# A change to a kernel

A Trainium2 kernel in raw Bass. Each change is traced through the code before it is run; then its result is given, and at the end why.

## The inputs

From the reference program:

~~~python
D_MODEL = 1024
BATCH = 1
SEQ = 256
DEPTH = 1
CHUNK = 64
Q_BLOCK = 128
RMS_EPS = 1e-6
ROPE_THETA = 10000.0
MAX_STREAM_OFFSET_CHUNKS = 512
DA_HEADS = 8
DA_HEAD_DIM = 64
DA_QK_WIDTH = DA_HEADS * 2 * DA_HEAD_DIM
DA_V_DIM = 2 * DA_HEAD_DIM
DA_V_WIDTH = DA_HEADS * DA_V_DIM
MLA_HEADS = 8
MLA_Q_RANK = 384
MLA_KV_RANK = 256
MLA_NOPE_DIM = 128
MLA_ROPE_DIM = 64
MLA_V_DIM = 128
MLA_QK_DIM = MLA_NOPE_DIM + MLA_ROPE_DIM
MLA_V_WIDTH = MLA_HEADS * MLA_V_DIM
IN_SPLITS = (DA_QK_WIDTH, DA_QK_WIDTH, DA_V_WIDTH, MLA_Q_RANK, MLA_KV_RANK, MLA_ROPE_DIM,
             D_MODEL, D_MODEL)
IN_COLS = sum(IN_SPLITS)
D_FF = ((8 * D_MODEL // 3 + 255) // 256) * 256
RET_HEADS = 8
RET_QK_DIM = 64
RET_V_DIM = 128
DSA_HEADS = 8
DSA_HEAD_DIM = 64
DSA_KV_LATENT = 128
IDX_HEADS = 8
IDX_DIM = 64
IDX_TOPK = 256
N_BUCKETS = 32
MAX_DISTANCE = 128
N_GROUPS = 4
EXPERTS_PER_GROUP = 4
N_EXPERTS = N_GROUPS * EXPERTS_PER_GROUP
EXPERT_FF = 256
EXPERT_TOPK = 2
MOE_BLOCK = 4096
def setup_inputs(seed=0):
    out = dict(first_inputs(seed))
    for name, value in second_inputs(seed + 1).items():
        if name != "x":
            out[name + "_2"] = value
    return out
def setup_inputs(seed=0):
    import zlib
    import numpy as np
    out = dict(_drawn_inputs(seed))
    spreads = {}
    factors = {'q_a_norm': 6.802,
     'kv_a_norm': 4.676,
     'b_ada_2': 8.0,
     'norm_mix_g_2': 5.597,
     'ret_gn_g_2': 8.0,
     'dsa_kv_norm_g_2': 8.0,
     'rel_bias_2': 6.849,
     'b_gate_2': 8.0,
     'norm_ffn_g_2': 5.275,
     'b_group_router_2': 8.0,
     'b_expert_router_2': 8.0}
    for name, (base, spread) in spreads.items():
        noise = np.random.default_rng([zlib.crc32(name.encode()), seed]).standard_normal(out[name].shape)
        drawn = base * np.exp(spread * noise) if base else spread * noise
        out[name] = __import__('jax').numpy.asarray(drawn.astype(out[name].dtype))
    for name, factor in factors.items():
        out[name] = (out[name] * factor).astype(out[name].dtype)
    return out
~~~

## The kernel

This version passes the check below. Parts that the changes do not touch are left out, as marked.

~~~python
from contextlib import ExitStack
import numpy as np
import concourse.bass as bass
from concourse import mybir
F32 = mybir.dt.float32
F32R = mybir.dt.float32r
I32 = mybir.dt.int32
ALU = mybir.AluOpType
ACT = mybir.ActivationFunctionType
AX = mybir.AxisListType
P = 128
D = 1024
S = 256
NT = S // P
DK = D // P
CHUNK = 64
HEADS = 8
W = 512
# ... lines 19 to 29 left out
MLA_QK = NOPE + ROPE
# ... lines 31 to 35 left out
N_EXP = 16
# ... lines 37 to 39 left out
RQ, RK, RV, RG, DQ, DKV, IQ, IK, IW = 0, 512, 1024, 2048, 3072, 3584, 3712, 4224, 4288
# ... lines 41 to 45 left out
SC_W = P + S
TWO_PI_PARTS = (6.28125, 0.0019350051879882812, 3.01991598819e-07)
ROUND = 12582912.0
SM_DA, SM_CQ, SM_CKV, SM_LT, SM_B, SM_END = 0, 128, 512, 768, 896, 916
# ... lines 50 to 60 left out
RET_FILL = [1] * 9
# ... lines 62 to 105 left out
def plan_blocks():
    order = [(f"in{n}", DK, "act") for n in (0, 1, 2, 3, 6, 7, 4, 5)]
    order += [(f"uq{n}", QR // P, "act") for n in range(3)]
    order += [(f"in{n}", DK, "act") for n in range(8, 12)]
    order += [(f"ukv{n}", KVR // P, "act") for n in range(4)]
# ... lines 111 to 117 stand in the diff
    blocks, number, unit, count = {}, 0, 0, {"act": 0, "dve": 0}
    names = []
# ... lines 120 to 132 left out
    order = [(f"x1.{g}", "dve") for g in range(4)]
# ... lines 134 to 174 left out
    for number, (name, engine) in enumerate(order):
# ... lines 176 to 179 left out
BLOCKS, BLOCK_NAMES, N_UNITS = plan_blocks()
TURNS, TURN_NAMES = plan_turns()
# ... lines 182 to 247 left out
class Counted:
    def __init__(self, engine, done):
        self.engine, self.done, self.n = engine, done, 0
# ... lines 251 to 253 left out
    def mark(self, instruction):
        self.n += 1
        instruction.then_inc(self.done, 1)
    def wait(self):
        self.engine.wait_ge(self.done, self.n)
def two_blocks(nc, ins, consts, one_hot_d, small_d, lambda_d, router_d, rel_rows, out):
    ctx = ExitStack()
    with ctx:
        homes = {}
        def sb(name, shape, dt=F32):
            homes[name] = -(-nc.sbuf_base // 32) * 32
            return ctx.enter_context(nc.sbuf_tensor(name, shape, dt))
# ... lines 266 to 269 left out
        def sem(name):
            return ctx.enter_context(nc.semaphore(name))
        c_col = sb("c_col", [P, DK])
        ones = sb("ones", [P, 1])
# ... lines 274 to 288 left out
        rows = sb("rows", [P, 4, D])
# ... lines 290 to 292 left out
        probs_t = sb("probs_t", [P, 2, SC_W])
        idk_t = sb("idk_t", [P, 2 * S])
        act_junk = idk_t[:, :].bitcast(mybir.dt.bfloat16)
        tmp = sb("tmp", [P, 2, W])
        router_parts = sb("router_parts", [P, DK, 40], F32R)
        router_hi, router_lo = router_parts[:, :, 0:20], router_parts[:, :, 20:40]
        trig = sb("trig", [P, 4, NT, 32])
        router = sb("router", [P, DK, 20])
        cst = sb("cst", [P, C_END])
# ... lines 302 to 309 stand in the diff
        lin = psum("lin", [P, 4, W])
        turn = psum("turn", [P, 2, W])
        sco = psum("sco", [P, 2, W])
        ident = cst[:, C_ID:C_ID + P]
# ... lines 314 to 334 left out
        qr_t = [va[0][:, g * S:(g + 1) * S] for g in range(HEADS // 2)]
        gate1 = mod[:, 2 * D:6 * D].rearrange("p (t n) -> p t n", t=NT)
# ... lines 337 to 342 stand in the diff
        sel_mask = zz[:, 0, IQ:IQ + SC_W]
        rel_b = [zz[:, h // 4, h % 4 * S:(h % 4 + 1) * S] for h in range(HEADS)]
        early_slots = [rows[:, r, :] for r in (0, 2, 3)]
        ada_slots = [carve(5632 + n * D, D)[0] for n in range(4)]
        mod_hi = arena_r[:, 9728:9728 + 4 * D].rearrange("p (g n) -> p g n", g=4)
# ... lines 348 to 410 left out
        for name, width, eps, n, tokens in JOBS:
# ... lines 412 to 434 left out
        evac = {"act": sem("blocks_evacuated_by_act"), "dve": sem("blocks_evacuated_by_dve")}
        turned = sem("turn_bank_filled")
        freed = {"act": sem("turn_bank_freed_by_act"), "dve": sem("turn_bank_freed_by_dve")}
        turn_hi = sem("turned_hi_ready")
        consts_in = sem("constants_landed")
        x_in = [sem(f"x_rows{t}_landed") for t in range(NT)]
        rows_in = [sem(f"rows{r}_landed") for r in range(3)]
# ... lines 442 to 447 left out
        shift_summed = sem("shift_and_scale_summed")
# ... lines 449 to 454 stand in the diff
        tables_in = sem("tables_landed")
        ident_in = sem("identity_landed")
        gain_turned = sem("first_gains_turned")
        gain_ready = sem("first_gains_in_columns")
        one_hot_in = sem("bucket_choice_landed")
        rows_used = sem("gaproducts_used")
# ... lines 461 to 464 left out
        tanh_ready = sem("gates_tanh_ready")
# ... lines 466 to 488 left out
        ret_scored = sem("retention_scores_ready")
        decay = sem("retention_decays_ready")
        decayed = sem("decayed_scores_ready")
        idx_scored = sem("index_scores_ready")
        relud = sem("index_scores_rectified")
# ... lines 494 to 582 left out
        def _(sp):
# ... lines 584 to 681 left out
            def load_experts():
# ... lines 683 to 697 left out
                for p in range(1, N_EXP):
                    if p + 1 == WORK.index(SMALL[0][0]):
                        sp.wait_ge(bases_ready, 2)
                    if p + 1 < N_EXP:
# ... lines 702 to 710 stand in the diff
            with sp.Fori(1, 2) as i:
                for j in range(2):
                    load("in0", i * (2 * W) + j * W, i * 8, BLOCKS["in0"][1] + 4 * j, True)
            def load_early(n):
                if n == 0:
                    sp.wait_ge(rows_used, 1)
# ... lines 717 to 729 left out
            sp.dma_start(rows[:, 1, :], row_source("ln_mix_post")).then_inc(rows_in[1], 16)
            load("wo0")
            sp.wait_ge(ada_done, 2 * DK)
            sp.dma_start(rows[:, 2, :], row_source("ln_ffn_pre")).then_inc(rows_in[2], 16)
            sp.dma_start(rows[:, 3, :], row_source("ln_ffn_post")).then_inc(rows_in[2], 16)
            load("wo1")
            load_mlp("FFN", N_FFN)
            with sp.Fori(0, 3) as i:
                for j in range(2):
# ... lines 739 to 747 stand in the diff
            sp.dma_start(rows[:, 0, :], row_source("norm_ffn_g_2")).then_inc(rows_in[0], 16)
# ... lines 749 to 755 stand in the diff
            load_gate_up(0, 0, (1,))
            load("xo0", parts=(2, 3))
# ... lines 758 to 779 left out
        def _(pool):
            step = Counted(pool, pool_step)
            step(pool.memset(st("neg_half"), -0.5))
            pool.memset(ones[:, :], 1.0).then_inc(mod_clear, 1)
# ... lines 784 to 786 left out
            def bias_row(c):
                pool.dma_start(mod[0:1, c], ins["b_ada_2"][:, c]).then_inc(bias_in, 16)
# ... lines 789 to 798 left out
            pool.dma_start(probs[:, 1, 0, 0:S], bass.AP(lambda_d.tensor, 0, [[0, P], [1, S]])).then_inc(consts_in, 16)
            pool.dma_start(small[:, :], bass.AP(small_d.tensor, 0, [[0, P], [1, SM_END]])).then_inc(consts_in, 16)
            pool.dma_start(rel_bias[:, :], ins["rel_bias_2"]).then_inc(consts_in, 16)
            pool.dma_start(probs_t[0:BUCKETS, 0, :], one_hot_d).then_inc(one_hot_in, 16)
            pool.dma_start(kv_up[:, :], ins["w_dsa_kv_up_2"][0]).then_inc(consts_in, 16)
# ... lines 804 to 806 left out
            def norm_job(name):
                number, at, width, eps, n, n_act, n_dve, tokens = jobs[name]
# ... lines 809 to 880 left out
            pool.wait_ge(rows_used, 3)
            pool.dma_start(rows[:, 0, :], row_source("norm_mix_g_2")).then_inc(pool_rows_in[0], 16)
            pool.dma_start(rows[:, 1, :], row_source("ret_gn_g_2")).then_inc(pool_rows_in[1], 16)
# ... lines 884 to 892 left out
            for n in range(2):
                pool.wait_ge(evac["act"], BLOCKS["jn0"][4] + n)
                for t in range(NT):
                    rotate(pool, step, tmp, zz[:, t, n * W:(n + 1) * W].rearrange("p (g a n) -> p g a n", g=8, a=2),
                           cst[:, C_COS2 + 32 * t:C_COS2 + 32 * t + 32], cst[:, C_SIN2 + 32 * t:C_SIN2 + 32 * t + 32],
# ... lines 898 to 903 stand in the diff
                tiles = bass.AP(rel_rows.tensor, a * 4 * REL_W + P - 1,
                                [[rel_row - 1, P], [REL_W, 4], [1, S]])
                pool.dma_start(zz[:, a, 0:4 * S].rearrange("p (h n) -> p h n", h=4), tiles).then_inc(rel_in, 16)
            def biased_mask(h):
# ... lines 908 to 911 left out
                pool.tensor_tensor(b[:, P:SC_W], rel_b[h], sel_mask[:, P:SC_W], ALU.add).then_inc(bm_ready, 1)
# ... lines 913 to 934 left out
            def last_gained(t, c, added):
                pool.wait_ge(x_ready, 3 * NT + added)
                pool.tensor_tensor(xn[:, t, c], x[:, t, c], rows[:, 1, c], ALU.mult).then_inc(fin_gained, 1)
            pool.wait_ge(rows_in[1], 32)
# ... lines 939 to 944 left out
        def _(act):
# ... lines 946 to 976 left out
            def fill(n, until=None):
                end = unit_at[0] + n if until is None else BLOCKS[until][1] + BLOCKS[until][2]
                while unit_at[0] < end:
# ... lines 980 to 990 stand in the diff
                    split_to(unit_at[0] + LEAD + 1)
                    unit_at[0] += 1
                    ended += [name for name in BLOCK_NAMES if sum(BLOCKS[name][1:3]) == unit_at[0]]
                return ended
            def evacuate(name):
                number, u0, units, _, _ = BLOCKS[name]
                act.wait_ge(used, u0 + units)
                bank = 2 * (number % 2)
                kind = name.rstrip("0123456789")
                n = int(name[len(kind):])
                if name in ("jn6", "jn7"):
# ... lines 1002 to 1004 left out
                    i.then_inc(evac["act"], 1)
                    return
                if name in TURNED_HEADS:
                    for j in range(2):
# ... lines 1009 to 1013 left out
                        i = act.activation(dst, lin[:, bank + j, :], ACT.Copy,
                                           scale=MLA_QK ** -0.5 if kind == "uq" else 1.0)
                    i.then_inc(evac["act"], 1)
                    return
                if name == "jn8":
                    for t in range(NT):
                        act.activation(zz[:, t, DKV:DKV + P], lin[:, bank + t, 0:P], ACT.Copy)
                        i = act.activation(zz[:, t, IN2_W - P:IN2_W], lin[:, bank + t, P:2 * P], ACT.Copy)
# ... lines 1022 to 1028 stand in the diff
                    elif kind == "in" and n < 6:
                        i = act.activation(qkv[:, t, n * W:(n + 1) * W], lin[:, bank + t, :], ACT.Copy,
                                           scale=rstd("x1", t))
                    elif kind == "in":
                        c, w = (n - 6) * W, IN1[n][1]
                        i = act.activation(lat[:, t, c:c + w], lin[:, bank + t, 0:w], ACT.Copy, scale=rstd("x1", t))
                    elif kind == "ukv":
                        i = act.activation(v1[t][:, (n - 2) * W:(n - 1) * W], lin[:, bank + t, :], ACT.Copy)
                    elif kind == "uq":
                        i = act.activation(q_rope[:, t, :], lin[:, bank + t, :], ACT.Copy)
                    else:
# ... lines 1040 to 1050 stand in the diff
                def pair(i, looped):
                    for j in range(2):
# ... lines 1053 to 1060 left out
                        bank = 2 * ((number + j) % 2)
# ... lines 1062 to 1064 left out
                        e.then_inc(evac["act"], 1)
# ... lines 1066 to 1084 left out
            def turned_copy(name, targets):
# ... lines 1086 to 1088 left out
                i.then_inc(freed["act"], 1)
# ... lines 1090 to 1168 left out
            def shift_copied(n0, n1):
                for n in range(n0, n1):
                    act.wait_ge(shift_summed, n + 1)
                    act.activation(mod[:, n * W:(n + 1) * W], sco[:, n % 2, :], ACT.Copy).then_inc(shift_out, 1)
# ... lines 1173 to 1200 left out
            scale = MLA_QK ** -0.5
# ... lines 1202 to 1264 left out
            wo_rooted(1)
            act.activation(st("route", 30, 1), st("neg_half", 0, 1), ACT.Silu)
# ... lines 1267 to 1277 stand in the diff
                    act.activation(act_s[:, t, :], lin[:, t, 0:EW], ACT.Silu, scale=scale(t)).then_inc(silud, 1)
            def mlp(name, label, n, scale=lambda t: 1.0):
# ... lines 1280 to 1282 left out
                for t in range(NT):
                    act.wait_ge(rstd_ready, jobs[f"x2.{t}"][0] + 1)
                    if t == 0:
                        act.wait_ge(ffn_first, 1)
                    else:
# ... lines 1288 to 1298 stand in the diff
                    act.wait_ge(turned, turn0 + e + 1 + shift_e)
                    act.activation(b_hi[:, 0:2, :], turn[:, 0, :].rearrange("p (k n) -> p k n", k=2), ACT.Copy)\
                        .then_inc(turn_hi, 1)
                    for j in range(1 if last else 6):
                        if j == 3:
                            silu_step(scale, u + 4, shift)
# ... lines 1305 to 1333 left out
            def u_rooted(label, t, number):
# ... lines 1335 to 1337 left out
                act.activation(rstd(label, t), ss(name, 1), ACT.Sqrt, scale=1.0 / D, bias=ss(name, 0)).then_inc(u_root, 1)
# ... lines 1339 to 1372 left out
            act.activation(mod[:, 10 * W:11 * W], sco[:, 0, :], ACT.Copy).then_inc(early_out, 1)
            block_loop("jn0", 3, zz)
            fill(0, "jn8")
            act.wait_ge(evac["act"], BLOCKS["jn8"][4])
# ... lines 1377 to 1382 left out
            turned_copy("rt2", [(rt_t[:, 2, :], bank_of("rt2"), 1.0)])
            fill(1)
            b = bank_of("lat")[:, 0:S].rearrange("p (t n) -> p t n", t=NT)
            turned_copy("lat", [(zz[:, :, DKV:DKV + 64], b[:, :, 0:64], 1.0),
                                (zz[:, :, DKV + 64:DKV + 128], b[:, :, 0:64], 1.0),
                                (probs_t[:, :, 0:64], zz[:, :, IK:IK + 64], 1.0),
                                (probs_t[:, :, 64:128], zz[:, :, IK:IK + 64], 1.0),
# ... lines 1390 to 1395 stand in the diff
            def gate_rows(t):
                if t:
                    act.wait_ge(gated_half, t)
                act.activation(tmp.rearrange("p a n -> p (a n)"), zz[:, t, RG:RG + D], ACT.Tanh, scale=0.5)\
                   .then_inc(tanh_ready, 1)
            for i in range(HEADS):
# ... lines 1402 to 1404 left out
                act.activation(probs[:, i % 2, 0, :], sco[:, i % 2, 0:SC_W], ACT.Relu).then_inc(relud, 1)
# ... lines 1406 to 1409 left out
            def ret_scale(n):
                act.wait_ge(mean_ready, n + 1)
                act.wait_ge(turned, TURNS[f"rto{n}"][0] + 1)
                b = bank_of(f"rto{n}")
                for t in range(NT):
                    i = act.activation(zz[:, t, RV + n * P:RV + (n + 1) * P], b[:, P * t:P * t + P], ACT.Identity,
                                       scale=rstd(f"ret{n}", t), bias=ss(f"ret{n}", 2 * t))
                i.then_inc(freed["act"], 1)
                act.wait_ge(freed["act"], TURNS[f"rto{n}"][2])
                act.nop().then_inc(ret_scaled, 1)
            for i in range(HEADS + 2):
                if i < HEADS:
                    if i < 2:
                        act.wait_ge(idx_acc, HEADS)
                    else:
                        act.wait_ge(decayed, i - 1)
# ... lines 1426 to 1432 left out
            for i in range(HEADS + 2):
                if i < 2:
# ... lines 1435 to 1437 left out
                    else:
# ... lines 1439 to 1443 left out
                        turned_hi("re.3", a_hi, 6, 2)
# ... lines 1445 to 1452 stand in the diff
                    probs_out(f"dsp{i - 1}", i - 1, "dso")
# ... lines 1454 to 1550 left out
            def y_first_gated(t):
# ... lines 1552 to 1556 left out
                for n in range(2):
                    act.activation(y_first[t][:, n * W:(n + 1) * W], y_bank[t][n], ACT.Copy,
                                   scale=st("gates", N_EXP * t, 1)).then_inc(y_first_out, 1)
# ... lines 1560 to 1604 left out
            for t in range(NT):
# ... lines 1606 to 1609 left out
                act.activation(xn[:, t, 0:W], xn[:, t, 0:W], ACT.Copy, scale=rstd("fin", t)).then_inc(fin_scaled, 1)
        @block.vector
        def _(dve):
# ... lines 1613 to 1639 left out
            def fill(n, until=None):
                end = unit_at[0] + n if until is None else BLOCKS[until][1] + BLOCKS[until][2]
                while unit_at[0] < end:
                    split_to(unit_at[0] + LEAD + 1)
                    unit_at[0] += 1
                    for name in BLOCK_NAMES:
                        if BLOCKS[name][1] + BLOCKS[name][2] == unit_at[0] and BLOCKS[name][3] == "dve":
                            evacuate(name)
            def evacuate(name):
                number, u0, units, _, _ = BLOCKS[name]
                dve.wait_ge(used, u0 + units)
                bank = 2 * (number % 2)
                kind = name.rstrip("0123456789")
# ... lines 1653 to 1668 stand in the diff
                    i.then_inc(done, 1)
                elif kind in ("pb", "do"):
                    gate = gate1 if kind == "pb" else gate2
                    for t in range(NT):
                        merge_rows(name, gate, t)
                        if name == "pb0" and t == 0:
                            split_to(unit_at[0] + LEAD + 1)
                    dve.nop().then_inc(done, 1)
                elif kind == "wo":
                    pass
                else:
                    for t in range(NT):
                        gated_rows(n, t, done if t == NT - 1 else None)
# ... lines 1682 to 1687 left out
            def merge_last(name, gate, label, next_block, count):
# ... lines 1689 to 1698 left out
                dve.nop().then_inc(evac["dve"], 1)
                unit_at[0] = u_next
            def gated_rows(n, t, done):
                c = slice(n * W, (n + 1) * W)
                bank = 2 * (BLOCKS[f"xo{n}"][0] % 2)
                dve.wait_ge(freed["act"], TURNS["ad5"][2])
# ... lines 1705 to 1709 left out
                else:
                    i.then_inc(done, 1)
# ... lines 1712 to 1761 left out
            def row_maxima(n, comps):
                dve.wait_ge(scored, n + 1)
                b = slice(0, 2) if comps == 2 else slice(n % 2, n % 2 + 1)
                late = sco[0:CHUNK, b, :].rearrange("p j (b c) -> p j b c", c=S)[:, :, :, CHUNK:P]
# ... lines 1766 to 2049 left out
            def modulation_low(g0):
                for g in (g0 + 2, g0 + 3):
                    dve.wait_ge(mod_rounded, g - 1)
                    dve.tensor_tensor(mod_r[:, g, :], mod[:, g * D:(g + 1) * D], mod_hi[:, g - 2, :].bitcast(F32),
                                      ALU.subtract).then_inc(mod_split, 1)
# ... lines 2055 to 2075 left out
            dve.nop().then_inc(rows_used, 1)
# ... lines 2077 to 2086 left out
            def gate_rows(t):
                dve.wait_ge(tanh_ready, t + 1)
                dve.wait_ge(pool_rows_in[1], 16)
                g = zz[:, t, RG:RG + D]
                step(dve.scalar_tensor_tensor(out=g, in0=tmp.rearrange("p a n -> p (a n)"), scalar=1.0, in1=g,
                                              op0=ALU.add, op1=ALU.mult))
                dve.nop().then_inc(gated_half, 1)
                step(dve.scalar_tensor_tensor(out=g, in0=g, scalar=0.5, in1=rows[:, 1, :], op0=ALU.mult,
# ... lines 2095 to 2100 stand in the diff
                for t in range(NT):
                    c = slice(0, P) if t == 0 else slice(P, SC_W)
                    w = zz[:, t, IW + i:IW + i + 1]
# ... lines 2104 to 2132 left out
            def ret_out(n):
                dve.wait_ge(ret_scaled, n + 1)
                v = zz[:, :, RV + n * P:RV + (n + 1) * P]
                dve.tensor_tensor(v, v, zz[:, :, RG + n * P:RG + (n + 1) * P], ALU.mult).then_inc(ret_done, 1)
            def ret_stats(n):
                dve.wait_ge(turned, TURNS[f"rto{n}"][0] + 1)
# ... lines 2139 to 2148 left out
            for i in range(HEADS):
                dve.wait_ge(ret_scored, i + 1)
                dve.wait_ge(decay, i + 1)
                dve.scalar_tensor_tensor(out=probs_t[:, i % 2, :], in0=sco[:, i % 2, 0:SC_W],
                                         scalar=64 ** -0.5, in1=probs[:, i % 2, 0, :], op0=ALU.mult,
                                         op1=ALU.mult).then_inc(decayed, 1)
# ... lines 2155 to 2187 left out
            for i in range(1, HEADS + 2):
# ... lines 2189 to 2191 left out
                    fill(DSA_FILL[i - 1])
                if i == HEADS:
# ... lines 2194 to 2201 stand in the diff
                    if h == HEADS - 1:
                        early_split(0)
# ... lines 2204 to 2206 left out
                    dve.tensor_tensor(b_lo[r, h // 2, :], bank_of(f"dso{h}")[r, 0:S],
                                      b_hi[r, h // 2, :].bitcast(F32), ALU.subtract).then_inc(freed["dve"], 1)
# ... lines 2209 to 2217 left out
            dve.nop().then_inc(evac["dve"], 1)
# ... lines 2219 to 2221 left out
            dve.nop().then_inc(evac["dve"], 1)
            split_to(u_next + 4)
            dve.wait_ge(rows_in[0], 32)
# ... lines 2225 to 2229 left out
            halves = (slice(0, W), slice(W, D))
# ... lines 2231 to 2243 left out
            dve.nop().then_inc(evac["dve"], 1)
# ... lines 2245 to 2300 left out
            bias = small[:, SM_B:SM_B + 20]
# ... lines 2302 to 2386 left out
            def expert_hidden(p):
                tokens = NT if dense(p) else 1
# ... lines 2389 to 2415 left out
            gate_in = per(st("gates"), N_EXP)
# ... lines 2417 to 2456 left out
            for p in range(1, N_EXP - 1):
                u = gate_up_unit(p + 1) + AHEAD
                expert_lo(p)
                late = p + 2 < N_EXP and dense(p + 1) and not dense(p)
# ... lines 2461 to 2488 left out
            halves = (slice(0, W), slice(W, D))
# ... lines 2490 to 2508 left out
        def _(pe):
# ... lines 2510 to 2520 left out
            def left(name):
                kind = name.rstrip("0123456789")
# ... lines 2523 to 2559 left out
            def product_unit(name, part, shift=0, first=None, tokens=(0, 1)):
# ... lines 2561 to 2575 left out
                wh = w_hi[:, u % NSLOT, :].rearrange("p (k n) -> p k n", k=UK)
                wl = w_lo[:, u % NSLOT, :].rearrange("p (k n) -> p k n", k=UK)
# ... lines 2578 to 2583 stand in the diff
                                  wh[:, k, 0:width], wl[:, k, 0:width], start, stop)
                if 1 in tokens:
# ... lines 2586 to 2592 left out
            def unit_high(name, part, t):
                bank, hi, lo, wh, wl, u, nk_all = unit_operands(name, part)
# ... lines 2595 to 2598 left out
            def unit_rest(name, part, t):
                bank, hi, lo, wh, wl, u, nk_all = unit_operands(name, part)
# ... lines 2601 to 2659 left out
            def fill(n, until=None):
                end = unit_at[0] + n if until is None else BLOCKS[until][1] + BLOCKS[until][2]
                while unit_at[0] < end:
                    for name in BLOCK_NAMES:
                        _, u0, units, _, _ = BLOCKS[name]
                        if u0 <= unit_at[0] < u0 + units:
                            if unit_at[0] == u0:
                                bank_free(name)
                            product_unit(name, unit_at[0] - u0)
                    unit_at[0] += 1
# ... lines 2670 to 2702 left out
            def turn_block(label, t, source, ready, count):
                if label == "x1":
                    pe.wait_ge(x_in[t], 16)
# ... lines 2706 to 2713 left out
            def pairs_freed(name):
                _, engine, count = TURNS[name]
                pe.wait_ge(freed[engine], count)
# ... lines 2717 to 2720 left out
            def weigh(name, p, v, width):
                b = turn_bank(name)
                pe.matmul(b[:, 0:width], p[:, 0:P], v[0], start=True, stop=True)
                pe.matmul(b[:, width:2 * width], p[:, P:2 * P], v[0], start=True, stop=False)
                pe.matmul(b[:, width:2 * width], p[:, 2 * P:3 * P], v[1], start=False, stop=True).then_inc(turned, 1)
# ... lines 2726 to 2729 left out
            def shift_sums(n0, n1):
                pe.wait_ge(ada_done, 2 * DK)
                for n in range(n0, n1):
                    if n >= 2:
                        pe.wait_ge(shift_out, n - 1)
                    pe.matmul(sco[:, n % 2, :], ones[:, :].broadcast_to([P, P]), mod[:, n * W:(n + 1) * W],
                              start=True, stop=True).then_inc(shift_summed, 1)
            def column_sums(bank, n):
                g, c = n // 2, slice(n % 2 * W, (n % 2 + 1) * W)
                pe.wait_ge(mod_split, g - 1)
                every = ones_r[:, :].broadcast_to([P, P])
                pe.matmul(bank, every, mod_hi[:, g - 2, c], start=True, stop=False)
                return pe.matmul(bank, every, mod_r[:, g, c], start=False, stop=True)
            def keep_clock(n):
# ... lines 2744 to 2756 stand in the diff
            pe.wait_ge(one_hot_in, 16)
            pe.wait_ge(consts_in, 96)
            b = turn_bank("bv")
            pe.matmul(b[0:HEADS, 0:SC_W], rel_bias[:, :], probs_t[0:BUCKETS, 0, :], start=True, stop=True)\
# ... lines 2761 to 2774 left out
            for i in range(HEADS + 2):
# ... lines 2776 to 2782 left out
                if i < HEADS:
                    pe.wait_ge(freed["act"], TURNS[f"qk{i}"][2])
# ... lines 2785 to 2796 left out
                if i >= 2:
                    h = i - 2
                    pe.wait_ge(freed["act"], TURNS[f"dap{h}"][2])
                    if h == 0:
                        pe.wait_ge(evac["act"], BLOCKS["in5"][4])
# ... lines 2802 to 2823 left out
            for i in range(HEADS + 2):
# ... lines 2825 to 2841 left out
                if i >= 2:
                    h = i - 2
                    pe.wait_ge(freed["act"], TURNS[f"mp{h}"][2])
# ... lines 2845 to 2856 left out
            def mlp(name, label, n, rows_label):
# ... lines 2858 to 2871 left out
                def first_gate_up(u):
                    for t in range(NT):
                        dst = lin[:, t, :].rearrange("p (a n) -> p a n", a=2)
                        c = slice(t * P, (t + 1) * P)
                        for half in range(2):
# ... lines 2877 to 2889 left out
                                i = pe.matmul(dst, a_lo[:, kt, c], rh, start=False, stop=kt == DK - 1)
                            if t == 1:
# ... lines 2892 to 2900 stand in the diff
                    pe.wait_ge(hi_ready, u + 2)
                    for n_ in range(2):
# ... lines 2903 to 2906 left out
                    pe.wait_ge(freed["dve"], freed0 + e)
# ... lines 2908 to 2932 left out
                def down(e, u, first=False, shift=0, shift_e=0):
                    pe.wait_ge(freed["dve"], freed0 + e + shift_e)
                    for k in range(2):
                        pe.wait_ge(lo_ready, u + k + 1 + shift)
                        s = (u + k) % NSLOT
                        for n_ in range(2):
                            wc = slice(n_ * W, (n_ + 1) * W)
                            for t in range(NT):
                                c = slice(t * P, (t + 1) * P)
                                i = three(y_bank[t][n_], b_hi[:, k, c], b_lo[:, k, c], w_hi[:, s, wc], w_lo[:, s, wc],
# ... lines 2943 to 2949 stand in the diff
                gate_up(u)
# ... lines 2951 to 2973 left out
            def banks_free(last):
                for engine in ("act", "dve"):
                    done = [BLOCKS[n][4] for n in BLOCK_NAMES if BLOCKS[n][3] == engine
                            and BLOCKS[n][1] <= BLOCKS[last][1]]
                    pe.wait_ge(evac[engine], max(done))
                    pe.wait_ge(freed[engine], max(TURNS[n][2] for n in TURN_NAMES[:turn_at[0] - 2]
# ... lines 2980 to 2994 left out
            column_sums(sco[:, 0, :], 10).then_inc(early_summed, 1)
# ... lines 2996 to 3009 left out
            pe.wait_ge(freed["act"], TURNS["lt"][2])
# ... lines 3011 to 3016 left out
            pe.wait_ge(freed["act"], TURNS["lat"][2])
            turn_all("dt4", [probs_t[:, t, 0:P] for t in range(NT)] + [zz[:, t, DKV:DKV + P] for t in range(NT)])
            fill(1)
            pe.wait_ge(evac["act"], BLOCKS["jn7"][4])
            pe.wait_ge(freed["act"], TURNS["dt4"][2])
            for g in range(HEADS // 2):
                if g:
                    pe.wait_ge(relud, 2 * g)
                halves = [slice(64 * a, 64 * a + 64) for a in range(2)]
                for a, r in enumerate(halves):
                    pe.matmul(sco[:, a, 0:P], idq_t[r, g, 0:P], idk_t[r, 0:P], start=True, stop=True)
                for a, r in enumerate(halves):
# ... lines 3029 to 3054 stand in the diff
                halves = [slice(64 * a, 64 * a + 64) for a in range(2)]
                for a, r in enumerate(halves):
                    pe.matmul(sco[:, a, 0:P], idq_t[r, 4 + i // 2, 0:P], idk_t[r, S:S + P], start=True, stop=True)
                for a, r in enumerate(halves):
                    pe.matmul(sco[:, a, P:SC_W], idq_t[r, 4 + i // 2, P:S], idk_t[r, S:2 * S], start=True, stop=True)\
# ... lines 3060 to 3078 left out
            for i in range(1, HEADS + 2):
# ... lines 3080 to 3101 left out
                if i >= 2:
                    h = i - 2
                    pe.wait_ge(freed["act"], TURNS[f"dsp{h}"][2])
# ... lines 3105 to 3107 left out
            bank, hi, lo, wh, wl, u, nk_all = unit_operands("do0", 1)
# ... lines 3109 to 3323 left out
            def expert_turn(p):
# ... lines 3325 to 3327 left out
                tokens = NT if dense(p) else 1
# ... lines 3329 to 3409 left out
def kernel(**inputs):
# ... lines 3411 to 3425 left out
    for name, value in [(n, a[n]) for n in _WEIGHTS] + list(packed.items()):
        arrays[f"in_{name}_dram"] = value
        aps[name] = nc.dram_tensor(f"in_{name}_dram", value.shape, mybir.dt.from_np(value.dtype),
                                   kind="ExternalInput").ap()
# ... lines 3430 to 3435 left out
~~~

## The check

Each version is built for the chip and then run in the instruction-level simulator with its race detector on. The run must end, and the outputs must be finite and agree with the reference within bounds. A version can fail by a data race, a semaphore race, a deadlock, NaN or inf, wrong values, a read of memory that it has not written, or a refusal by the build. The simulator fills memory that was never written with NaN and refuses most reads of bytes that still belong to an earlier tile.

## Change 1, to the kernel above

~~~diff
--- before.py
+++ after.py
@@ -111,7 +111,7 @@
     order += [(f"{n}", DK, "dve") for n in ("pa0", "pa1", "pb0", "pb1", "wo0", "wo1")]
     order += [("FFN", 6 * N_FFN, None)]
     order += [(f"jn{n}", DK, "act") for n in (0, 1, 2, 3, 4, 5, 6, 8, 7)]
-    order += [(f"gt{n}", DK, "dve") for n in range(4)]
+    order += [(f"gt{n}", DK, "act") for n in range(4)]
     order += [("ro0", DK, "dve"), ("ro1", DK, "dve"), ("do0", DK // 2, "dve"), ("do1", DK // 2, "dve")]
     order += [("xo0", DK, "dve"), ("xo1", DK, "dve")]
     order += [("MOE", 6 * N_EXP, None)]
@@ -302,8 +302,11 @@
         small = sb("small", [P, SM_END])
         fold = sb("fold", [40, 20])
         ones_r = sb("ones_r", [P, 1], F32R)
+        minus_r = sb("minus_r", [P, 1], F32R)
         raw_r = rounded("raw", [P, NSLOT, UW])
         rows_r = rounded("rows", [P, 4, D])
+        bias_raw = rows[0:2, 2:4, :].rearrange("p a n -> p (a n)")
+        bias_parts = rows_r[:, 2:4, :].rearrange("p a n -> p (a n)")
         mod_r = rounded("mod", [P, 6, D])
         arena_r = rounded("arena", [P, N_ARENA])
         probs_r = rounded("probs", [P, 3, S])
@@ -337,6 +340,7 @@
         zz, bt1 = carve(0, NT, Z_W)
         rt_t, bt2 = carve(bt1, 4, 2 * S)
         gate2, bt3 = carve(bt2, NT, 2 * D)
+        bias_hi = arena_r[0:2, bt2:bt2 + 2 * D]
         idq_t = mod[:, 0:2 * D].rearrange("p (g n) -> p g n", g=8)
         assert max(at4, bt3) <= N_ARENA
         dv = zz[:, :, DQ:DQ + 2 * 64]
@@ -449,6 +453,10 @@
         shift_out = sem("shift_and_scale_copied")
         mod_rounded = sem("high_modulation_products_ready")
         mod_split = sem("low_modulation_products_ready")
+        gate_clear = sem("gates_bias_rows_cleared")
+        gate_in = sem("gates_bias_landed")
+        bias_high = sem("gates_bias_high_part_ready")
+        bias_split = sem("gates_bias_parts_ready")
         early_summed = sem("early_rows_summed")
         early_out = sem("early_rows_copied")
         gated_half = sem("retention_gates_begun")
@@ -702,9 +710,9 @@
                         load_gate_up(p + 1, expert(p + 1))
                     load_down(p, expert(p))
             sp.dma_start(cst[:, 0:P], consts[:, 0:P]).then_inc(ident_in, 16)
-            sp.dma_start(x[:, 0, :], ins["x"][0, 0:P, :]).then_inc(x_in[0], 16)
             sp.dma_start(rows[0:DK, 0, 0:P], ins["ln_mix_pre"].rearrange("a (k p) -> (a k) p", p=P))\
               .then_inc(rows_in[0], 16)
+            sp.dma_start(x[:, 0, :], ins["x"][0, 0:P, :]).then_inc(x_in[0], 16)
             load("in0")
             sp.dma_start(x[:, 1, :], ins["x"][0, P:S, :]).then_inc(x_in[1], 16)
             load("in1")
@@ -739,9 +747,6 @@
                     load("jn0", i * (2 * W) + j * W, i * 8, BLOCKS["jn0"][1] + 4 * j)
             for name in ("jn6", "jn8", "jn7"):
                 load(name)
-            sp.wait_ge(rows_used, 4)
-            gate_src = bass.AP(ins["b_gate_2"].tensor, 0, [[0, P], [1, 2 * D]])
-            sp.dma_start(rows[:, 2:4, :].rearrange("p a n -> p (a n)"), gate_src).then_inc(rows_in[2], 16)
             for n in range(4):
                 load(f"gt{n}")
             sp.wait_ge(rows_used, 5)
@@ -749,7 +754,7 @@
             sp.dma_start(rows[:, 1, :], row_source("norm_final_g_2")).then_inc(rows_in[1], 16)
             for name in ("ro0", "ro1", "do0", "do1"):
                 load(name)
-            sp.wait_ge(evac["dve"], BLOCKS["gt3"][4])
+            sp.wait_ge(evac["act"], BLOCKS["gt3"][4])
             load_gate_up(0, 0, (0,))
             load("xo0", parts=(0, 1))
             sp.wait_ge(scored, 3 * HEADS)
@@ -898,6 +903,10 @@
                            trig[:, 3, t, :], 8)
             pool.nop().then_inc(roped_qk, 1)
             norm_jobs("lt", "lt")
+            pool.wait_ge(rows_used, 4)
+            pool.memset(rows[:, 2:4, :].rearrange("p a n -> p (a n)"), 0.0).then_inc(gate_clear, 1)
+            pool.wait_ge(gate_clear, 1)
+            pool.dma_start(bias_raw, bass.AP(ins["b_gate_2"].tensor, 0, [[0, 2], [1, 2 * D]])).then_inc(gate_in, 16)
             pool.wait_ge(turned, TURNS["rt3"][0] + 1)
             pool.wait_ge(bv_copied, 32)
             for a in range(2):
@@ -980,11 +989,9 @@
                     split_to(unit_at[0] + LEAD + 1)
                     unit_at[0] += 1
                     for name in BLOCK_NAMES:
-                        if BLOCKS[name][1] + BLOCKS[name][2] == unit_at[0]:
-                            if BLOCKS[name][3] == "act":
-                                evacuate(name)
-                        if name in ("gt0", "gt1", "gt2") and sum(BLOCKS[name][1:3]) + 2 == unit_at[0]:
-                            gate_tanh(name)
+                        late = 1 if name[:2] == "gt" else 0
+                        if BLOCKS[name][1] + BLOCKS[name][2] + late == unit_at[0] and BLOCKS[name][3] == "act":
+                            evacuate(name)
             def split_ahead(n):
                 ended = []
                 for _ in range(n):
@@ -1022,7 +1029,9 @@
                     i.then_inc(evac["act"], 1)
                     return
                 for t in range(NT):
-                    if kind == "in" and n >= 8:
+                    if kind == "gt":
+                        i = act.activation(gate2[:, t, n * W:(n + 1) * W], lin[:, bank + t, :], ACT.Tanh, scale=0.5)
+                    elif kind == "in" and n >= 8:
                         c = (n - 8) * W
                         i = act.activation(gate1[:, t, c:c + W], lin[:, bank + t, :], ACT.Tanh,
                                            scale=st("half_r", t, 1))
@@ -1040,11 +1049,6 @@
                         w = LOADS[name][2]
                         i = act.activation(zz[:, t, n * W:n * W + w], lin[:, bank + t, 0:w], ACT.Copy)
                 i.then_inc(evac["act"], 1)
-            def gate_tanh(name):
-                n = int(name[2:])
-                act.wait_ge(evac["dve"], BLOCKS[name][4])
-                g = gate2[:, :, n * W:(n + 1) * W]
-                act.activation(g, g, ACT.Tanh, scale=0.5).then_inc(tanh_ready, 1)
             def block_loop(first, pairs, target, scale=lambda t: 1.0, start=None):
                 number, u0, units, _, _ = BLOCKS[first]
                 assert u0 + LEAD <= split_at[0] <= u0 + 4 and unit_at[0] == u0
@@ -1267,11 +1271,9 @@
             unit_at[0] = u_next
             act.wait_ge(x_ready, 1)
             squares("x2.0", [x[:, 0, :]])
-            shift_copied(0, 1)
             for g in (2, 3):
                 rows_hi_bank("x2", g)
-                if g == 2:
-                    shift_copied(1, 2)
+                shift_copied(g - 2, g - 1)
             def silu_step(scale, u_end, shift=0):
                 act.wait_ge(used, u_end + shift)
                 for t in range(NT):
@@ -1288,11 +1290,10 @@
                         act.wait_ge(used, u + 4)
                     act.activation(act_s[:, t, :], lin[:, t, 0:EW], ACT.Silu, scale=scale(t)).then_inc(silud, 1)
                     if t == 0:
-                        shift_copied(2, 3)
                         act.wait_ge(x_ready, NT)
                         squares("x2.1", [x[:, 1, :]])
                         split_to(u + 6)
-                shift_copied(3, 4)
+                shift_copied(2, 4)
                 split_to(u + 4 + LEAD)
                 u += 4
                 def one(e, u, last=False, shift=0, shift_e=0, behind_first=None):
@@ -1390,6 +1391,9 @@
                                 (dv[:, :, 0:64], b[:, :, 64:128], 1.0),
                                 (dv[:, :, 64:128], b[:, :, 64:128], 1.0)])
             turned_copy("rt3", [(rt_t[:, 3, :], bank_of("rt3"), 1.0)])
+            act.wait_ge(gate_in, 16)
+            act.activation(minus_r[:, :], ones[:, :], ACT.Copy, scale=-1.0)
+            act.activation(bias_hi, bias_raw, ACT.Copy).then_inc(bias_high, 1)
             fill(0, "jn7")
             turned_copy("dt4", [(idk_t[:, :], bank_of("dt4"), 1.0)])
             fill(1)
@@ -1445,8 +1449,6 @@
                         fill(DSA_FILL[1])
                     continue
                 fill(DSA_FILL[i])
-                if i == 4:
-                    gate_tanh("gt3")
                 if i < HEADS:
                     exps(2 * HEADS + i, 1)
                 if i <= HEADS:
@@ -1653,16 +1655,10 @@
                 n = int(name[len(kind):])
                 c = slice(n * W, (n + 1) * W)
                 done = evac["dve"]
-                if kind == "gt":
-                    dve.wait_ge(rows_in[2], 48)
-                    bias = rows[:, 2 + n // 2, (n % 2) * W:(n % 2) * W + W]
-                    for t in range(NT):
-                        i = dve.tensor_tensor(gate2[:, t, c], lin[:, bank + t, :], bias, ALU.add)
-                    i.then_inc(done, 1)
-                elif kind in ("pa", "ro"):
+                if kind in ("pa", "ro"):
                     gate = gate1 if kind == "pa" else gate2
                     if kind == "ro":
-                        dve.wait_ge(tanh_ready, NT + 4)
+                        dve.wait_ge(evac["act"], BLOCKS["gt3"][4])
                     for t in range(NT):
                         i = dve.scalar_tensor_tensor(out=gate[:, t, c], in0=gate[:, t, c], scalar=1.0,
                                                      in1=lin[:, bank + t, :], op0=ALU.add, op1=ALU.mult)
@@ -2095,6 +2091,9 @@
                                               op1=ALU.mult))
                 if t == 1:
                     dve.nop().then_inc(rows_used, 1)
+            dve.wait_ge(bias_high, 1)
+            dve.scalar_tensor_tensor(out=bias_parts[0:2, :], in0=bias_hi.bitcast(F32), scalar=ident[0:2, 1:2],
+                                     in1=bias_raw, op0=ALU.mult, op1=ALU.subtract).then_inc(bias_split, 1)
             fill(1)
             for i in range(HEADS):
                 dve.wait_ge(relud, i + 1)
@@ -2194,8 +2193,6 @@
                     fill(DSA_FILL[i])
                 if 2 <= i < HEADS:
                     rows_normalised(2 * HEADS + i)
-                if i == 3:
-                    evacuate("gt3")
                 if i >= 2:
                     h = i - 2
                     r = slice(64 * (h % 2), 64 * (h % 2) + 64)
@@ -2578,6 +2575,12 @@
                 for k in range(min(UK, nk_all - part * UK)):
                     kt = part * UK + k
                     start, stop = kt == 0, kt == nk_all - 1
+                    if start and name[:2] == "gt":
+                        pe.wait_ge(bias_split, 1)
+                        n, start = int(name[2:]), False
+                        for t in tokens:
+                            pe.matmul(lin[:, 2 * (number % 2) + t, :], minus_r[:, :].broadcast_to([P, P]),
+                                      bias_parts[:, n * W:(n + 1) * W], start=True, stop=False)
                     for t in tokens:
                         c = slice(t * P, (t + 1) * P)
                         i = three(lin[:, 2 * (number % 2) + t, 0:width], hi[:, k0 + kt, c], lo[:, k0 + kt, c],
@@ -2744,13 +2747,13 @@
                 for _ in range(n):
                     pe.matmul(sco[:, 1, 0:P], ident, ident, start=True, stop=True)
             pe.wait_ge(ident_in, 16)
+            pe.wait_ge(rows_in[0], 16)
+            pe.transpose(sco[:, 0, 0:DK], rows[0:DK, 0, 0:P], ident[0:DK, 0:DK]).then_inc(gain_turned, 1)
             keep_clock(4)
             pe.wait_ge(x_in[0], 16)
             turn_all("x1.0", [col(x[:, 0, :], k) for k in range(4)])
-            pe.wait_ge(rows_in[0], 16)
-            pe.transpose(sco[:, 0, 0:DK], rows[0:DK, 0, 0:P], ident[0:DK, 0:DK]).then_inc(gain_turned, 1)
             turn_all("x1.1", [col(x[:, 0, :], k) for k in range(4, 8)])
-            keep_clock(8)
+            keep_clock(6)
             block_loop("in0", 2, "x1", 0, x)
             fill(0, "in4")
             fill(2)
@@ -2892,9 +2895,9 @@
                                 i.then_inc(used, 2)
                         if t == 0:
                             i.then_inc(ffn_first, 1)
-                            shift_sums(0, 2)
+                            shift_sums(0, 1)
                             turn_x2(2)
-                            shift_sums(2, 3)
+                            shift_sums(1, 2)
                             turn_x2(3)
                 def last_down(e, u):
                     pe.wait_ge(turn_hi, HI_MADE[f"{label}{e}"])
@@ -2943,7 +2946,7 @@
                                           first and k == 0, False)
                         i.then_inc(used, 1)
                 first_gate_up(u)
-                shift_sums(3, 4)
+                shift_sums(2, 4)
                 assert turn_at[0] == turn0
                 u += 4
                 turn_hidden(0)
@@ -3029,26 +3032,24 @@
                     pe.matmul(sco[:, a, P:SC_W], idq_t[r, g, P:S], idk_t[r, 0:S], start=True, stop=True)\
                       .then_inc(idx_scored, 1)
                 fill(IDX_FILL[g])
-            for i in range(HEADS + 1):
-                if i == 0:
-                    fill(RET_FILL[0])
-                if i < HEADS:
-                    pe.wait_ge(freed["act"], TURNS[f"rt{i // 2}"][2])
-                    if i < 2:
-                        pe.wait_ge(relud, HEADS)
-                    else:
-                        pe.wait_ge(decayed, i - 1)
-                    r = slice(64 * (i % 2), 64 * (i % 2) + 64)
-                    q, k = rt_t[r, i // 2, 0:S], rt_t[r, i // 2, S:2 * S]
-                    b = sco[:, i % 2, :]
-                    pe.matmul(b[:, 0:S], k[:, 0:P], q[:, 0:S], start=True, stop=True)
-                    pe.matmul(b[:, S:SC_W], k[:, P:S], q[:, P:S], start=True, stop=True).then_inc(ret_scored, 1)
-                if i >= 1:
-                    fill(RET_FILL[i])
-                    h = i - 1
-                    pe.wait_ge(decayed, i)
-                    weigh(f"rto{h}", probs_t[:, h % 2, :], [zz[:, t, RV + h * P:RV + (h + 1) * P] for t in range(NT)],
-                          P)
+            def retention_scores(i):
+                pe.wait_ge(freed["act"], TURNS[f"rt{i // 2}"][2])
+                halves = [slice(64 * a, 64 * a + 64) for a in range(2)]
+                q, k = rt_t[:, i // 2, 0:S], rt_t[:, i // 2, S:2 * S]
+                for a, r in enumerate(halves):
+                    pe.matmul(sco[:, a, 0:S], k[r, 0:P], q[r, 0:S], start=True, stop=True)
+                for a, r in enumerate(halves):
+                    pe.matmul(sco[:, a, S:SC_W], k[r, P:S], q[r, P:S], start=True, stop=True).then_inc(ret_scored, 1)
+            fill(RET_FILL[0])
+            pe.wait_ge(relud, HEADS)
+            retention_scores(0)
+            for i in range(1, HEADS + 1):
+                fill(RET_FILL[i])
+                h = i - 1
+                pe.wait_ge(decayed, i)
+                weigh(f"rto{h}", probs_t[:, h % 2, :], [zz[:, t, RV + h * P:RV + (h + 1) * P] for t in range(NT)], P)
+                if i % 2 == 0 and i < HEADS:
+                    retention_scores(i)
             def sparse_scores(i):
                 if i:
                     pe.wait_ge(copied, i)
~~~

### Trace

1. Hunks, in order.
 - plan: `gt0..gt3` move from dve to act; `BLOCKS[..][4]` counts follow.
 - buffers: `minus_r`, `bias_raw`, `bias_parts` (rows 2:4), `bias_hi` (arena from `bt2`), four semaphores.
 - SP: gains load before `x`; the `gate_src` load and its `rows_in[2]` increment go; an evac wait moves to act.
 - Pool: memset of rows 2:4, then a two-partition DMA, `gate_in`.
 - ACT: gt evacuated one unit late with Tanh; `gate_tanh` removed; shift copies regrouped; `minus_r` and `bias_hi` written.
 - DVE: gt branch removed; ro waits on act; `bias_parts` computed; `evacuate("gt3")` removed.
 - PE: bias matmul opens each gt bank; gain transpose moved; shift sums regrouped; retention scores in pairs.

2. Bias value. `ident[0:2,1:2]` is 0 on partition 0 and 1 on partition 1. The output `bias_hi*ident - bias_raw` is therefore -b (rounded on write, -hi) on partition 0 and hi-b = -lo on partition 1. Partitions 2..127 are 0 from the memset. PE multiplies by `minus_r` = -1 and sums: hi+lo = b, in every output row. Columns `n*W:(n+1)*W` of 2048 match gt n, the same slices as the old `rows[:, 2 + n // 2, ...]`. Tanh then uses scale 0.5 on product plus bias, as before.

3. Accumulation. At kt = 0, `start` becomes False after a `start=True` matmul per token in bank `2*(number%2)+t`. That write covers all 128 partitions and 512 columns, so per the Trainium skill's PSUM page its bits are set there and later matmuls add. Each token has its own bank, so neither start clears the other. `bank_free(name)` runs before `product_unit`. For parts 1..3 kt is nonzero and no bias is added again.

4. Writers before the PE read. Pool: `wait_ge(rows_used, 4)`, memset with `gate_clear`, `wait_ge(gate_clear, 1)`, DMA with `gate_in` 16. ACT: `wait_ge(gate_in, 16)`, `minus_r`, then `bias_hi` with `bias_high`. ACT is strict FIFO and the later instruction carries the increment, so `minus_r` is covered. DVE waits `bias_high`, writes in place element for element, increments `bias_split`; PE waits 1. `ones` comes from Pool's early memset; ACT has already waited on `shift_summed`, whose matmul reads it. All 128 partitions of `bias_parts` have been written. Can the memset through the F32 name offend a check on F32R operands? The printed lines show no such check and zero is exact in any rounding; the body of `rounded` is left out, so a small doubt stays.

5. Operands. The DVE instruction has two SBUF tensors and a pointer scalar, all from partition 0, so the start quadrants agree. `minus_r` broadcast has the form of `ones_r`. Does `gate_in = per(st("gates"), N_EXP)` clash with the semaphore? It is assigned inside `def _(dve)`, local there; the printed waiter and incrementer are in ACT and Pool. Closed.

6. Old bytes under `bias_hi`. `rows_used` 4 was already the gate on overwriting rows 2:4; count 5 belongs to `t == 1` in `gate_rows`. With `IW` = 4288 plus 8 columns, if `Z_W` is 4296 then bt2 is about 2*4296+2048 = 10640, and `bias_hi` ends near 12688. `mod_hi` covers 9728..13824, so groups 2, 3 and 4 overlap it, while group 5 starts at 12800. ACT's early copy of block 10 precedes the new write and follows PE's `column_sums(..., 10)`. Sums before that one are complete, since matmuls finish in order; whether any for groups 2..4 comes later is left out. DVE reads `bias_hi` before `bias_split`, and the first gt evacuation needs PE past it, so Tanh cannot overwrite it early.

7. Deadlock question: PE's `fill(1)` after dt4 may enter gt0 before `idx_scored`. Does `bias_split` need something later? The DVE lines stand directly after the `gate_rows` definition and before `fill(1)` and the relud loop, so no `gate_rows` call lies between. `bias_high` comes from ACT before `fill(0, "jn7")`. Pool reaches its part after `norm_jobs("lt", "lt")`, before waiting for rt3; `rows_used` 4 is plausibly the DVE nop shown before that definition. No cycle through printed lines.

8. Gate evacuation. Late is one unit. Loads such as `i * 8` with `4 * j` give 4 units per block. gt0 is evacuated one unit into gt1, and PE needs its bank only at gt2, four units after gt0's end. ro0 needs gt2 and ro1 needs gt3, with equal slack. The ACT condition hits each name once if `unit_at` advances through `fill`. The explicit DVE `evacuate("gt3")` suggests that DVE skips that end somewhere unprinted; whether ACT crosses gt3 end+1 outside `fill` is left out, though for i >= 2 the DSA loop calls `fill(DSA_FILL[i])`. DVE ro waits `BLOCKS["gt3"][4]` on act, one ro0 unit after gt3, ahead of ro0's end. This is the largest residual risk.

9. Removed counts. `tanh_ready` now gets only `gate_rows` 1 and 2, and DVE waits `t + 1`; the `NT + 4` wait is gone. `rows_in[2]` stops at 32 and its 48 wait is gone. Both closed for printed waits.

10. Retention. Pairs are issued at 0, 2, 4, 6. At i = 2 PE has waited `decayed` 2, so heads 0 and 1 have been read from sco before the pair overwrites it. Does DVE overwrite `probs_t[:, 1]` too early for head 3? `ret_scored` 4 follows weigh(1) in PE order, and matmuls finish in order. Head 2 follows weigh(0) likewise. Last pair 6, 7: issued after `decayed` 6 and weigh(5); loop i = 8 issues none. Increments total 8. Row tile 0:64 writes bank a = 0 and 64:128 writes a = 1, so different row tiles never write one bank at the same time, which the Trainium skill's PSUM page requires. Fills of 1 precede the pair, and splitting runs LEAD ahead. Closed.

11. Shift sums. PE issues n=0, turn 2, n=1, turn 3, then 2 and 3 waiting `shift_out` 1 and 2. ACT copies 0 after hi bank 2 and 1 after hi bank 3, before its SiLU; 2 and 3 come after both SiLUs. PE's wait for 2 is met without the SiLUs, so there is no cycle. Reuse of sco follows ACT's later `turn_hi`.

12. Gain transpose uses sco bank 0, `keep_clock` bank 1; the load precedes it on SP and `rows_in[0]` 16 is waited. Closed.

13. Weighing: no failure follows from a printed line. The riskiest new access is PE's read of all partitions of `bias_parts`, closed by `pe.wait_ge(bias_split, 1)` through the Pool, ACT and DVE chain. What remains is the unseen unit stepping at gt3 and the unseen arena use. The forecast is a pass.

Verdict before the run: it passes the check (chance of passing: 77 in 100).

### Result

The version read memory that it had not written, or went out of bounds.

~~~text
RuntimeError: Attempt to read data for sbuf tensor rows_r_50 (id: 39) accessed memory that's potentially conflicting with
  - rows (line 265, 
~~~

## Trying a fix

The message, cut after "line 265", names a read through `rows_r` of bytes whose conflicting owner is `rows`. Line 265 is the return of `sb`, where `rows` is allocated. The change's `pool.memset(rows[:, 2:4, :]...)` writes all 128 partitions as `rows`; the DMA rewrites partitions 0 and 1, also as `rows`. The DVE instruction then writes only `bias_parts[0:2, :]` as `rows_r`. The new PE matmul reads all 128 partitions of `bias_parts`, so partitions 2 to 127 still belong to `rows`. Step 4 checked that these bytes were written, but not under which tensor. A repair that keeps this read must write every read partition through `rows_r`. Widening the ACT and DVE instructions does so with rounded F32R outputs; widening `bias_hi` also keeps its reads inside one tensor. `bias_hi` and `gate2` show no second slip.

~~~diff
--- before.py
+++ after.py
@@ -306,5 +306,5 @@
         raw_r = rounded("raw", [P, NSLOT, UW])
         rows_r = rounded("rows", [P, 4, D])
-        bias_raw = rows[0:2, 2:4, :].rearrange("p a n -> p (a n)")
+        bias_raw = rows[:, 2:4, :].rearrange("p a n -> p (a n)")
         bias_parts = rows_r[:, 2:4, :].rearrange("p a n -> p (a n)")
         mod_r = rounded("mod", [P, 6, D])
@@ -341,5 +341,5 @@
         rt_t, bt2 = carve(bt1, 4, 2 * S)
         gate2, bt3 = carve(bt2, NT, 2 * D)
-        bias_hi = arena_r[0:2, bt2:bt2 + 2 * D]
+        bias_hi = arena_r[:, bt2:bt2 + 2 * D]
         idq_t = mod[:, 0:2 * D].rearrange("p (g n) -> p g n", g=8)
         assert max(at4, bt3) <= N_ARENA
@@ -907,5 +907,5 @@
             pool.memset(rows[:, 2:4, :].rearrange("p a n -> p (a n)"), 0.0).then_inc(gate_clear, 1)
             pool.wait_ge(gate_clear, 1)
-            pool.dma_start(bias_raw, bass.AP(ins["b_gate_2"].tensor, 0, [[0, 2], [1, 2 * D]])).then_inc(gate_in, 16)
+            pool.dma_start(bias_raw[0:2, :], bass.AP(ins["b_gate_2"].tensor, 0, [[0, 2], [1, 2 * D]])).then_inc(gate_in, 16)
             pool.wait_ge(turned, TURNS["rt3"][0] + 1)
             pool.wait_ge(bv_copied, 32)
@@ -2093,5 +2093,5 @@
                     dve.nop().then_inc(rows_used, 1)
             dve.wait_ge(bias_high, 1)
-            dve.scalar_tensor_tensor(out=bias_parts[0:2, :], in0=bias_hi.bitcast(F32), scalar=ident[0:2, 1:2],
+            dve.scalar_tensor_tensor(out=bias_parts, in0=bias_hi.bitcast(F32), scalar=ident[:, 1:2],
                                      in1=bias_raw, op0=ALU.mult, op1=ALU.subtract).then_inc(bias_split, 1)
             fill(1)
~~~

DVE now writes all 128 partitions of `bias_parts` before `bias_split`, so the PE read meets only bytes of `rows_r`. Partitions 2 to 127 hold zero in `bias_raw` and `bias_hi`, and `ident[:, 1:2]` is zero there, so they add nothing. No count or space changes. The wider `bias_hi` touches the same arena columns in more partitions; their earlier users are partly left out. A fault hidden behind the read, such as the gt3 stepping, remains possible. Chance of passing: 77 in 100.

The patched version passed the check.

The run confirms the diagnosis for this check: no second fault showed, though the patched version was not run on a chip. The printed part of the message names neither the reading instruction nor the partitions; both come from the code. The patch removes the mismatch, since every partition read now has a writer named `rows_r`, and keeps the whole change. By the code the DVE instruction only writes zeros again over zeros in partitions 2 to 127 of `bias_parts`, so PE reads the same values as before and only the check is satisfied. Its price is a `bias_hi` on all 128 partitions of the arena. A memset through `bias_parts.bitcast(F32)` is another place to mend, untested. That `gate2` shows no slip was partly a guess: the body of `carve` is left out.

## Why change 1 failed

The check's stated rule decides: most reads of bytes that still belong to an earlier tile are refused, even when they hold the right values. Before the change, DVE read the bias under `rows`, the name its DMA wrote.

On a chip the zeros are there, ordered by `gate_clear`, `gate_in`, `bias_high` and `bias_split`, and zero bits are zero in either dtype. By the code only the checker objects. The failing version was not run on a chip.

The trace in hindsight. Step 4 went wrong: "All 128 partitions of `bias_parts` have been written." It counted bytes, not the name that wrote them. It then asked about the memset "through the F32 name", but only as a matter of F32R operands and rounding, and answered "The printed lines show no such check", keeping only a small doubt.

The printed code was enough to raise the fault. The body of `rounded` is left out, but the trace already took `rows` and `rows_r` as two names for the same bytes. Asking for the writer of partition 2 under `rows_r` finds none in the change.

Step 13 rightly calls this the riskiest new access, but repeats the mistake by closing it with `pe.wait_ge(bias_split, 1)`, which orders the read but does not change which tensor the bytes belong to. Its finding that no failure follows from a printed line, and its forecast of a pass, fall with that; so does step 8's ranking of the gt3 stepping as the largest residual risk. The risks that it left open, the unit stepping at gt3 and the arena use, did not show when the patched version ran.

To carry over. When a change reads an aliased tensor such as `rows_r`, compare the bytes read, by partition and column, with the bytes last written under that same name; a write through the alias, such as a memset, can put the right values there but leaves the bytes the alias's in this simulator.
